# A change to a kernel

A Trainium2 kernel in Tile. Each change is traced through the code before it is run; then its result is given, and at the end why.

## The inputs

From the reference program:

~~~python
D_MODEL = 1024
BATCH = 1
SEQ = 512
DEPTH = 1
D_MIX = D_MODEL
HEAD_DIM = 64
ATTN_HEADS = (D_MIX // 2) // HEAD_DIM
ATTN_DIM = ATTN_HEADS * HEAD_DIM
CONV_DIM = D_MIX - ATTN_DIM
CONV_K = 3
IDX_HEADS = 8
IDX_DIM = 64
IDX_SCALE = (IDX_DIM ** -0.5) * (IDX_HEADS ** -0.5)
TOPK_KEYS_MAX = 256
QUERY_BLOCK = 128
ROPE_THETA = 500000.0
ROPE_DIM = HEAD_DIM // 4
N_EXPERTS = 64
TOP_K_EXPERTS = 8
EXPERT_DIM = 256
SHARED_DIM = 256
ROUTED_SCALE = 2.5
DISPATCH_BLOCK = 128
EPS = 1e-6
IN_SPLITS = (CONV_DIM, CONV_DIM, CONV_DIM, ATTN_DIM, ATTN_DIM, ATTN_DIM,
             IDX_HEADS * IDX_DIM, IDX_DIM, IDX_HEADS)
IN_COLS = sum(IN_SPLITS)
DEPTH_2 = 2
CHUNK = 64
Q_BLOCK = 128
N_MIXERS = 2
N_A = (DEPTH_2 + 1) // 2
N_B = DEPTH_2 // 2
MLA_HEADS = 8
MLA_NOPE = 128
MLA_ROPE = 64
MLA_V = 128
MLA_Q_RANK = 384
MLA_KV_RANK = 256
MLA_IN = MLA_Q_RANK + MLA_KV_RANK + MLA_ROPE
ROPE_THETA_2 = 10000.0
DIFF_HEADS = 8
DIFF_HEAD_DIM = 64
DIFF_V = 2 * DIFF_HEAD_DIM
def setup_inputs(seed=0):
    out = dict(first_inputs(seed))
    for name, value in second_inputs(seed + 1).items():
        if name != "x":
            out[name + "_2"] = value
    return out
def setup_inputs(seed=0):
    import zlib
    import numpy as np
    out = dict(_drawn_inputs(seed))
    spreads = {}
    factors = {'q_norm_g': 8.0,
     'k_norm_g': 8.0,
     'kidx_norm_g': 5.12,
     'mla_g_q_2': 8.0,
     'mla_g_kv_2': 8.0,
     'diff_lam_k1_2': 2.908,
     'diff_lam_q2_2': 56.472,
     'diff_lam_k2_2': 200.0,
     'diff_g_sub_2': 70.75}
    for name, (base, spread) in spreads.items():
        noise = np.random.default_rng([zlib.crc32(name.encode()), seed]).standard_normal(out[name].shape)
        drawn = base * np.exp(spread * noise) if base else spread * noise
        out[name] = __import__('jax').numpy.asarray(drawn.astype(out[name].dtype))
    for name, factor in factors.items():
        out[name] = (out[name] * factor).astype(out[name].dtype)
    return out
~~~

## The kernel

This version passes the check below. Parts that the changes do not touch are left out, as marked.

~~~python
import math
from contextlib import ExitStack, contextmanager
import numpy as np
import concourse.bass as bass
import concourse.tile as tile
from concourse import mybir
from concourse.bass import IndirectOffsetOnAxis
from concourse._compat import with_exitstack
F32 = mybir.dt.float32
F32R = mybir.dt.float32r
BF16 = mybir.dt.bfloat16
I32 = mybir.dt.int32
AF = mybir.ActivationFunctionType
OP = mybir.AluOpType
AX = mybir.AxisListType
PSUM = bass.MemoryType.PSUM
DRAM = bass.MemoryType.DRAM
S = 512
D = 1024
NT = 4
HEADS = 8
NE = 64
CAP = 128
DFF = 2816
ALPHA = 4.0 ** 0.25
LAMBDA_INIT = 0.8 - 0.6 * math.exp(-0.3)
# ... lines 27 to 32 stand in the diff
NR=3; RQ=3; RV=2
NF=7
BU=1
ADA='aaaaaaaa'
# ... lines 37 to 60 left out
class _Stream:
    def __init__(self, k, jobs, raw=4, ahead=1):
        self.k, self.jobs = k, jobs
        self.raw, self.ahead = raw, ahead
# ... lines 65 to 98 left out
    def _split(self):
        i = self.ns
        kind = self.jobs[i][1]
        if kind:
            t, n, v = self.rawt.pop(i)
            H, L = self.k.slot(F32R, "wh"), self.k.slot(F32R, "wl")
# ... lines 105 to 118 left out
    def get(self, joint=False):
# ... lines 120 to 133 left out
        H, L, n, v = self.hl.pop(i)
# ... lines 135 to 156 left out
class _K:
    def __init__(self, ctx, tc, a, out):
# ... lines 159 to 162 left out
        self.work = ctx.enter_context(tc.tile_pool(name="work", bufs=4))
        self.psum = ctx.enter_context(tc.tile_pool(name="psum", bufs=8, space=PSUM))
        self.dram = ctx.enter_context(tc.tile_pool(name="dram", bufs=1, space=DRAM))
# ... lines 166 to 170 left out
    def slot(self, dt=F32, name="s", shape=None):
        t = self.heap.tile([128, 2048], dt, name=name, tag="h")
        return t
    def ps(self):
        return self.psum.tile([128, 512], F32, name="b", tag="b")
    def sm(self, shape, name, dt=F32, bufs=None):
        return self.small.tile(shape, dt, name=name, bufs=bufs)
    def t2k(self, name="t2k"):
        return self.work.tile([128, 512], F32, name=name, tag="t2k")
# ... lines 180 to 183 left out
    def split(self, H, L, x, scale=None):
        nc = self.nc
        if scale is None:
            nc.scalar.activation(H, x, AF.Copy)
            nc.vector.tensor_tensor(out=L, in0=x, in1=H.bitcast(F32), op=OP.subtract)
        else:
            nc.scalar.activation(H, x, AF.Copy, scale=scale)
            nc.vector.scalar_tensor_tensor(L, x, scale, H.bitcast(F32), op0=OP.mult, op1=OP.subtract)
    def mm3(self, ps, s, m, start, stop):
        mm = self.nc.tensor.matmul
        mm(ps, s[0], m[1], start=start, stop=False)
        mm(ps, s[1], m[0], start=False, stop=False)
        mm(ps, s[0], m[0], start=False, stop=stop)
# ... lines 197 to 199 left out
        V = self.nc.vector
# ... lines 201 to 222 left out
    def bcast_row(self, ap, n, name, pool=None, eng=None):
        t = (pool or self.const).tile([128, n], F32, name=name)
        src = bass.AP(tensor=ap.tensor, offset=ap.offset, ap=[[0, 128], [1, n]])
        (eng or self.nc.scalar).dma_start(out=t, in_=src)
        return t
    def trs(self, H, L, srcs, scale=None):
        n = len(srcs)
        ps = self.ps()
# ... lines 231 to 242 left out
    def proj(self, hT, nk, tiles, n=512, hook=None, w=None):
        ps = [self.ps() for _ in range(NT)]
# ... lines 245 to 256 left out
    def by_tile(self, part, done, early=()):
# ... lines 258 to 260 left out
        for tt in range(NT):
            pss = part(tt)
# ... lines 263 to 294 left out
        w, ps = self.head.pop(0)
        self.cols(xT, w, ps, slice(256, 512))
        return ps
    def chunks(self, name, n):
        t = {}
        def f(kc, cnt=1):
# ... lines 301 to 303 left out
            H, L = t[j]
# ... lines 305 to 310 left out
        for tt in range(NT):
# ... lines 312 to 318 left out
    def tok_tiles(self, name):
        t = [self.slot(F32, name) for _ in range(2)]
        return lambda tt: t[tt // 2][:, (tt % 2) * 1024:(tt % 2) * 1024 + 1024]
# ... lines 322 to 332 left out
    def plan_attn(self):
        head = self.plan_win(3072)
        j = self.plan_ada([2, 0]) + head[:1] + self.plan_ada([3, 1])
        first = head[1:] + self.plan_win(3584, 72) + self.plan_win(2048) + self.plan_win(1536)
        first += self.plan_win(2560)
        rest = self.plan_ada([8, 9, 6, 7, 4, 5, 10, 11])
# ... lines 339 to 346 left out
        V = self.nc.vector
# ... lines 348 to 351 left out
        V.tensor_tensor(out=A, in0=t[:, :, 0:16], in1=bc(cc), op=OP.mult)
        V.tensor_tensor(out=B[:, :, 0:8], in0=t[:, :, 8:16], in1=bc(ss[:, 0:8]), op=OP.mult)
        V.tensor_tensor(out=B[:, :, 8:16], in0=t[:, :, 0:8], in1=bc(ss[:, 8:16]), op=OP.mult)
        V.tensor_tensor(out=t[:, :, 0:16], in0=A, in1=B, op=OP.add)
    def rope_tables(self):
        nc, V = self.nc, self.nc.vector
# ... lines 358 to 364 left out
        V.tensor_tensor(out=ang, in0=pf[:, :, None].to_broadcast([128, NT, 8]),
                        in1=inv[:, None, :].to_broadcast([128, NT, 8]), op=OP.mult)
# ... lines 367 to 370 left out
        r, rest = ang, 2 * math.pi
# ... lines 372 to 385 left out
        V.tensor_tensor(out=ra, in0=ra, in1=r, op=OP.max)
# ... lines 387 to 396 left out
    def heads_T(self, dst, ps, g=None, scale=None):
        nc, V = self.nc, self.nc.vector
# ... lines 399 to 406 left out
        def put(tt, t):
            H, L = dst(0, 4)
            q = slice(tt * 128, tt * 128 + 128)
            self.trs(H[:, :, q], L[:, :, q], [t[:, c * 128:c * 128 + 128] for c in range(4)], scale)
        for tt in range(NT):
# ... lines 412 to 428 left out
    def attn_block(self):
        nc, V, a, st = self.nc, self.nc.vector, self.a, self.st
# ... lines 431 to 434 left out
        st.raw, st.ahead = 2, 1
        st.pump(0)
        X = self.tok_tiles("x")
        xin = a["x"][0].rearrange("(t p) d -> p t d", p=128)
        for tt in range(NT):
# ... lines 440 to 449 left out
        st.raw = 6
# ... lines 451 to 453 left out
        for tt in range(NT):
# ... lines 455 to 477 left out
        def turn(n):
            for tt in range(NT):
                H, L = hT(4 * n, 4)
# ... lines 481 to 515 left out
        self.A2, self.gate2 = rows[1][:, :1024], rows[1][:, 1024:]
        todo = [8, 9, 6, 7, 4, 5, 10, 11]
        wait = []
        def ada_sum():
            n, t = wait.pop(0)
# ... lines 521 to 542 left out
        def ada_work():
            for i, n in enumerate(todo):
# ... lines 545 to 574 left out
                wait.append((n, t))
# ... lines 576 to 623 left out
        work = lambda qt: wk[:, (qt - 1) * 512:(qt - 1) * 512 + (qt + 1) * 128]
# ... lines 625 to 671 left out
        st.raw = RQ
        self.todo.insert(0, self.heads_T(qT, self.proj(hT, 8, (0, 4), hook=ada_feed), gain["q_norm_g"], gcol["q_norm_g"]))
        st.raw = RV
        vt = self.chunks("v", 4)
        ps = self.proj(hT, 8, (0, 4), hook=ada_feed)
        for tt in range(NT):
# ... lines 678 to 713 left out
        st.raw, st.ahead = 2, 1
# ... lines 715 to 724 left out
        def value(h, pT):
# ... lines 726 to 731 left out
            H, L = mixa(h // 2)
# ... lines 733 to 749 left out
        st.raw, st.ahead = 3, 1
# ... lines 751 to 807 left out
        for _ in fill or ():
            pass
    def soft_exp(self, ps, nk, name, bufs):
        nc, V = self.nc, self.nc.vector
        nm = self.sm([128, 1], "nm", bufs=4)
        V.tensor_reduce(nm, ps[:, :nk], AX.X, OP.max, negate=True)
        p = self.sm([128, 512], name, bufs=bufs)
        sm = self.sm([128, 1], "sum", bufs=6)
        nc.scalar.activation(p[:, :nk], ps[:, :nk], AF.Exp, bias=nm, accum_out=sm)
        return p, sm
    def attend(self, heads, logits, value, fill=None, n=0, bufs=3, ready=None):
        V = self.nc.vector
# ... lines 820 to 822 left out
        def B(h, qt):
            pr[h, qt] = self.soft_exp(lg.pop((h, qt)), (qt + 1) * 128, "p", bufs)
# ... lines 825 to 830 left out
        def E(h, qt):
            if qt == 0:
                pT[h] = [self.slot(F32R, x).rearrange("p (a b) -> p a b", b=512) for x in ("pth", "ptl")]
            self.place(pT[h], qt, pr.pop((h, qt))[0])
        def F(h, qt):
            if qt == NT - 1:
                value(h, pT.pop(h))
        self.pipeline([(h, qt) for h in heads for qt in range(NT)], [(A, 0), (B, 1), (C, 2), (F, 4), (E, 3)], fill, n, ready)
    def to_T1(self, X, hT, tt):
        for j in range(2):
            H, L = hT(4 * j, 4)
            q = slice(tt * 128, tt * 128 + 128)
            self.trs(H[:, :, q], L[:, :, q],
                     [X(tt)[:, (4 * j + i) * 128:(4 * j + i) * 128 + 128] for i in range(4)])
    def moe_units(self):
        cap = lambda r: next(c for e, c in CAPS if r < e)
        u = [((r,), (128,)) for r in range(FIX)]
# ... lines 848 to 857 stand in the diff
            for m in range(len(ranks)):
                ops.append(("up", u, m))
                if q:
                    ops.append(q.pop(0))
            q += [("down", u, m) for m in range(len(ranks))]
        return ops + q
    def plan_moe(self):
# ... lines 865 to 871 left out
        def weight(nms, k, r, ks):
            def f():
                if r < FIX:
                    v = [a[nm][0, r].rearrange("(p k) n -> p k n", k=k)[:, ks] for nm in nms]
                else:
                    if r not in regs:
                        regs[r] = self.nc.sync.value_load(self.perm[0:1, r:r + 1], min_val=0, max_val=NE - 1)
                    v = [a[nm][0, bass.ds(regs[r], 1)].rearrange("e (p k) n -> p (e k) n", k=k)[:, ks] for nm in nms]
                return v if len(v) > 1 else v[0]
            return f() if r < FIX else f
        ops = self.moe_ops()
        for i, (op, u, m) in enumerate(ops):
            r = units[u][0][m]
            if op == "up":
                j += [(weight(("w1", "w3"), 8, r, slice(4 * h, 4 * h + 4)), True) for h in range(2)]
                if i == 1:
                    j.append((kp(a["ws2"][0], 2), True))
            else:
                j.append((weight(("w2",), 2, r, slice(0, 2)), None))
        return j
    def moe_begin(self, hT):
        q = slice(0, 256)
        def f():
            self.st.raw, self.st.ahead = 4, 1
# ... lines 896 to 904 left out
    def moe_consts(self):
        nc, V, a, P = self.nc, self.nc.vector, self.a, self.outer
        tmp = self.t2k()
        io = tmp[:, 0:256].bitcast(I32)
        nc.gpsimd.iota(io, pattern=[[1, 256]], base=0, channel_multiplier=0)
        self.iota_b = P.tile([128, 256], BF16, name="iota_b")
# ... lines 911 to 915 left out
        self.before = P.tile([128, 128], BF16, name="before")
        V.tensor_scalar(self.before, self.iota_b[:, :128], self.pid, None, OP.is_gt)
        self.ident_b = P.tile([128, 128], BF16, name="ident_b")
# ... lines 919 to 935 left out
        self.idc = P.tile([128, NT, 3], BF16, name="idc")
        V.tensor_copy(self.idc[:, :, 0], self.pid.to_broadcast([128, NT]))
        for tt in range(NT):
            V.memset(self.idc[:, tt, 1:2], float(tt * 128))
        V.memset(self.idc[:, :, 2:3], 1.0)
        self.acc = self.dram.tile([S + CAP, D], F32, name="acc")
    def moe_pads(self):
        nc, V = self.nc, self.nc.vector
# ... lines 944 to 948 left out
        w, n, ps = self.head[i]
# ... lines 950 to 952 left out
    def moe_block(self, hT, h2d, x1d):
        nc, V, a, st = self.nc, self.nc.vector, self.a, self.st
        st.raw, st.ahead = MOE_RAW, 0
        late = slice(256, 512)
        self.moe_cols(hT, 0, late)
        units = self.moe_units()
        blocks = [(ranks, b, rows) for ranks, nb in units for b, rows in enumerate(nb)]
        NB = len(blocks)
        iota_b, pid, before, ident_b, ones = self.iota_b, self.pid, self.before, self.ident_b, self.ones
        rb, tie, evb, slot_row, idc = self.rb, self.tie, self.evb, self.slot_row, self.idc
        ms = self.slot(F32, "ms")
        dummy = self.sm([128, 1], "dummy", bufs=1)
        nc.scalar.activation(dummy, pid, AF.Sigmoid)
        rt = self.t2k()[:NE]
        nc.scalar.activation(rt, self.head[0][2][:NE], AF.Copy)
        st.pump(st.ns)
        st.more()
        acc = self.acc
        Mb = self.const.tile([128, NT, NE], BF16, name="Mb")
        Mp = self.const.tile([128, NT, NE], BF16, name="Mp")
        pos = self.const.tile([128, NT, NE], F32, name="pos")
        pos_b = self.const.tile([128, NT, NE], BF16, name="pos_b")
# ... lines 975 to 978 left out
        self.perm = self.const.tile([1, NE], I32, name="perm")
        ig = self.const.tile([128, NB], I32, name="ig")
        isc = self.const.tile([128, NB], I32, name="isc")
        isc2 = self.const.tile([64, NB], I32, name="isc2")
        gt = self.const.tile([128, NB], F32, name="gt")
        def pack(v, g, tmp):
            rest = g
            for i in range(3):
                V.tensor_copy(v[:, :, :, i], rest)
                if i < 2:
                    r2 = tmp[i]
                    V.tensor_tensor(out=r2, in0=rest, in1=v[:, :, :, i], op=OP.subtract)
                    rest = r2
        def tables(c, ig, is_):
            n = c.shape[1]
            tk = self.sm([128, 8], "tk")[:, :n]
            nv = self.sm([128, 8], "nv")[:, :n]
            V.tensor_tensor(out=tk, in0=c[:, :, 0], in1=c[:, :, 1], op=OP.add)
            V.tensor_scalar(nv, c[:, :, 2], -1.0, 1.0, OP.mult, OP.add)
            V.scalar_tensor_tensor(ig, nv, 4096.0, tk, op0=OP.mult, op1=OP.add)
            V.scalar_tensor_tensor(is_, nv, slot_row, tk, op0=OP.mult, op1=OP.add)
        def gates(c, gt):
# ... lines 1001 to 1012 stand in the diff
                                in0=iota_b[:, None, b * 128:b * 128 + w].to_broadcast([128, NT, w]),
                                in1=pos_b[:, :, r + m:r + m + 1].to_broadcast([128, NT, w]), op=OP.is_equal)
        def cut(i):
            return max(c for c in cuts if c <= i), min(c for c in cuts if c > i)
        def table_step(i):
# ... lines 1018 to 1022 left out
            for tt in range(NT):
                nc.tensor.matmul(pend[0][:, (i - lo) * 3:(i - lo) * 3 + 3], masks[i][:, tt], idc[:, tt],
# ... lines 1025 to 1027 left out
            if i + 1 == hi:
# ... lines 1029 to 1031 left out
                tables(c[:, :n], ig[:, lo:hi], isc[:, lo:hi])
                V.tensor_copy(isc2[:, lo:hi], isc[64:, lo:hi])
                if lo:
                    gate_end(i, pend[0])
# ... lines 1036 to 1041 stand in the diff
            for tt in range(NT):
                nc.tensor.matmul(ps[:, o:o + 3 * n], P[:, tt], vals[:, tt, r:r + n].rearrange("p n c -> p (n c)"),
                                 start=tt == 0, stop=tt == NT - 1)
        def gate_end(i, ps):
            lo, hi = cut(i)
            n = hi - lo
            c = self.sm([128, 8, 3], "tg")
            src = ps[:, 32:80].rearrange("p (n c) -> p n c", c=6)
            V.tensor_copy(c[:64, :n], src[:64, :n, 0:3])
            x = lo
            while x < hi:
                y = x
                while y < hi and len(blocks[y][0]) == len(blocks[x][0]):
                    y += 1
                s = 3 * (len(blocks[x][0]) - 1)
                V.tensor_copy(c[64:, x - lo:y - lo], src[64:, x - lo:y - lo, s:s + 3])
                x = y
            gates(c[:, :n], gt[:, lo:hi])
        nt = [0]
        def table_upto(n):
            while nt[0] < min(n, NB):
                table_step(nt[0])
                nt[0] += 1
        def gather(x, idx):
            nc.gpsimd.indirect_dma_start(out=x, out_offset=None, in_=h2d,
                                         in_offset=IndirectOffsetOnAxis(ap=idx, axis=0),
                                         bounds_check=S - 1, oob_is_err=False)
        def scatter(o, idx):
            nc.gpsimd.indirect_dma_start(out=acc, out_offset=IndirectOffsetOnAxis(ap=idx, axis=0),
                                         in_=o, in_offset=None, compute_op=OP.add)
        xg = self.tok_tiles("xg")
        ng = [0]
        def gather_upto(n):
            while ng[0] < min(n, NB):
                i = ng[0]
                table_upto(min(c for c in cuts if c > i))
                ranks, _, rows = blocks[i]
                rows += 64 * (len(ranks) - 1)
                gather(xg(i % 4)[:rows], ig[:rows, i:i + 1])
                ng[0] += 1
        te = lambda x: x.rearrange("p (t e) -> p t e", e=NE)
        def route():
# ... lines 1084 to 1087 left out
            sc, bz, wk, _ = [te(ms[:, i * 256:i * 256 + 256]) for i in range(4)]
# ... lines 1089 to 1167 left out
        def shared():
# ... lines 1169 to 1175 left out
            def act(f, pg, pu):
                sg = self.t2k()
                nc.scalar.activation(sg, pg, AF.Silu)
                V.tensor_tensor(out=sg, in0=sg, in1=pu, op=OP.mult)
                self.split(*sT(f), sg)
# ... lines 1181 to 1189 left out
        def shared_down():
# ... lines 1191 to 1193 left out
            for tt in range(NT):
                q = slice(tt * 128, tt * 128 + 128)
                o = sh[:, (tt % 2) * 1024:(tt % 2) * 1024 + 1024]
                for n in range(2):
                    ps = self.ps()
                    c = slice(n * 512, n * 512 + 512)
                    for f in range(2):
                        H, L = sT(f)
# ... lines 1202 to 1208 left out
        work = shared()
        for j, n in enumerate(route()):
# ... lines 1211 to 1213 left out
            for _ in range(n):
                next(work, None)
        for _ in work:
            pass
        def xpose(x):
            t = self.slot(F32R, "xet")
            xv = x.rearrange("p (d k) -> p k d", k=8)
            for j in range(2):
                self.trs(t[:, j * 512:j * 512 + 512].rearrange("p (a b) -> p a b", b=128),
                         t[:, 1024 + j * 512:1536 + j * 512].rearrange("p (a b) -> p a b", b=128),
                         [xv[:, 4 * j + i] for i in range(4)])
            r = lambda t: t.rearrange("p (a b) -> p a b", b=128)
            return r(t[:, :1024]), r(t[:, 1024:])
        def up(ps, xT, w, half):
            o = ps.rearrange("p (m n) -> p m n", m=2)
            for kk in range(4):
                kc = 4 * half + kk
                self.mm3(o, (xT[0][:, kc], xT[1][:, kc]), (w[0][:, :, kk], w[1][:, :, kk]), kc == 0, kc == 7)
        def act(sg, ps, rows):
            nc.scalar.activation(sg[rows, :256], ps[rows, :256], AF.Silu)
            V.tensor_tensor(out=sg[rows, 256:], in0=sg[rows, :256], in1=ps[rows, 256:], op=OP.mult)
        def act_t(sg):
            av = sg[:, 256:].rearrange("p (f k) -> p k f", k=2)
            t = self.small.tile([128, 256], F32, name="aet", bufs=4)
            ps = self.ps()
            for f in range(2):
                self.tr(ps[:, f * 128:f * 128 + 128], av[:, f])
            nc.scalar.activation(t, ps[:, :256], AF.Copy)
            return t
        def down(aT, w, gate, o, rows):
            for n in range(2):
                ps = self.ps()
                c = slice(n * 512, n * 512 + 512)
                for f in range(2):
                    nc.tensor.matmul(ps, aT[:, f * 128:f * 128 + 128], w[:, f, c], start=f == 0, stop=f == 1)
                if n:
# ... lines 1250 to 1255 stand in the diff
        st.raw, st.ahead = LR, LA
        ops = self.moe_ops()
        xT, sgs, aTs, outs, ready = {}, {}, {}, {}, []
        half = []
        def transpose_in(u):
            if u < len(units):
                for b in range(first[u], first[u + 1]):
                    xT[b] = xpose(xg(b % 4))
        def acts(u, m, pss):
            ranks, nb = units[u]
            rows = slice(64 * m, 64 * m + 64) if len(ranks) > 1 else slice(0, 128)
            if m == 0:
                sgs[u] = [self.t2k("sg") for _ in nb]
            for sg, ps in zip(sgs[u], pss):
                act(sg, ps, rows)
            if m + 1 == len(ranks):
                ready.append(u)
        def acts_t():
            for u in ready:
                aTs[u] = [act_t(sg) for sg in sgs.pop(u)]
            ready.clear()
        def overflow():
            W = 96
# ... lines 1279 to 1286 left out
            for (e, c0), (_, c1) in zip(CAPS, CAPS[1:]):
# ... lines 1288 to 1292 left out
            cn = self.sm([NE, 4], "cn", bufs=1)
            V.tensor_copy(cn, psq[:NE, 0:4])
            fl = self.sm([NE, NB4], "fl", bufs=1)
# ... lines 1296 to 1301 stand in the diff
            tot = self.sm([128, NB4 + 1], "tot", bufs=1)
            V.memset(tot, 0.0)
            for b in range(NB4):
                V.tensor_tensor(out=tot[:, b + 1:b + 2], in0=tot[:, b:b + 1], in1=psf[:, NB4 + b:NB4 + b + 1], op=OP.add)
            pl = self.sm([NE, NB4], "pl", bufs=1)
# ... lines 1307 to 1313 stand in the diff
            V.tensor_copy(col[:, 0], cn[:, 2:3].to_broadcast([NE, 128]))
            V.tensor_copy(col[:, 1], pid[:NE].to_broadcast([NE, 128]))
# ... lines 1316 to 1321 stand in the diff
                                     start=b == 0, stop=b == NB4 - 1)
            ll = self.const.tile([128, 3, W + 1], F32, name="ll")
            V.memset(ll, 0.0)
            V.tensor_copy(ll[:, :, 0:W], lst[:, 0:3 * W].rearrange("p (a b) -> p a b", b=W))
            li = self.const.tile([128, 1], I32, name="li")
            nov = self.const.tile([128, 1], I32, name="nov")
# ... lines 1328 to 1342 stand in the diff
                for tt in range(NT):
                    nc.scalar.dma_start(out=X(tt), in_=x1d[tt * 128:tt * 128 + 128])
                self.mla_consts()
            if op == "up":
                bs = range(first[u], first[u + 1])
                table_upto(min(nt[0] + 2, ng[0] + 10))
                for i in range(nt[0], min(nt[0] + 2, ng[0] + 12, NB)):
# ... lines 1350 to 1352 left out
                pss = [self.ps() for _ in bs]
                for b, ps in zip(bs, pss):
                    up(ps, xT[b], w, 0)
                acts_t()
                w = st.get(True)
                for b, ps in zip(bs, pss):
                    up(ps, xT[b], w, 1)
                if m + 1 == len(ranks):
                    transpose_in(u + 1)
                    gather_upto(first[min(u + 2, len(units))] + 3)
                acts(u, m, pss)
            else:
                if u in ready:
# ... lines 1366 to 1371 stand in the diff
                        if not half:
                            t = self.slot(F32, "eo")
                            half.extend([t[:, 1024:], t[:, :1024]])
                        outs[u].append(half.pop())
                for b, n in enumerate(nb):
# ... lines 1377 to 1458 stand in the diff
        self.row(t[:, D:], b, l * D, D)
        return t[:, :D], t[:, D:]
    def ln_half(self, X, lst, tt, n):
        if n == 0:
            lst[tt] = self.sm([128, 2, 6], "ln_st", bufs=4)
        self.nc.vector.bn_stats(lst[tt][:, n], X(tt)[:, n * 512:n * 512 + 512])
    def ln(self, y, st, g, b):
        V = self.nc.vector
# ... lines 1467 to 1469 left out
        V.scalar_tensor_tensor(y, y, mv[:, 0:1], g, op0=OP.subtract, op1=OP.mult)
        V.scalar_tensor_tensor(y, y, r, b, op0=OP.mult, op1=OP.add)
    def ln_done(self, X, rows, add, out):
        hT, save = out
        lst = {}
        def half(tt, ps, n):
            add(tt, ps, n)
            self.ln_half(X, lst, tt, n)
        def f(tt, *pss):
            for i, ps in enumerate(pss):
                half(tt, ps, 2 - len(pss) + i)
            self.ln(X(tt), lst[tt], *rows)
# ... lines 1482 to 1488 left out
    def reload(self, d):
        Y = self.tok_tiles("y")
        for tt in range(NT):
# ... lines 1492 to 1494 left out
        V = self.nc.vector
# ... lines 1496 to 1499 left out
    def out_proj(self, mix, X, rows, out, early):
        V = self.nc.vector
# ... lines 1502 to 1504 left out
        _, done = self.ln_done(X, rows, add, out)
        ws = [self.st.get() for _ in range(2)]
        self.by_tile(lambda tt: [self.part(mix, self.ps(), tt, [(4, w)]) for w in ws], done, [early] if early else ())
    def rope_f(self, t, tab):
        V = self.nc.vector
        G = t.shape[1]
        A = self.t2k()[:, :G * 64].rearrange("p (g d) -> p g d", d=64)
        bc = lambda x: x[:, None, :].to_broadcast([128, G, x.shape[1]])
        V.tensor_tensor(out=A[:, :, 0:32], in0=t[:, :, 32:64], in1=bc(tab[:, 64:96]), op=OP.mult)
        V.tensor_tensor(out=A[:, :, 32:64], in0=t[:, :, 0:32], in1=bc(tab[:, 96:128]), op=OP.mult)
        V.tensor_tensor(out=t, in0=t, in1=bc(tab[:, 0:64]), op=OP.mult)
        V.tensor_tensor(out=t, in0=t, in1=A, op=OP.add)
    def plan_mla(self):
# ... lines 1518 to 1522 left out
        j.append((uq[:, :, :, 128:192], True))
        for i in range(4):
            hs = slice(2 * i, 2 * i + 2)
            j.append(([uq[:, :, hs, 0:128], uk[:, :, hs, :]], True))
        return j + self.plan_sq(a["mla_w_o_2"][0])
    def mla_consts(self):
        nc, a = self.nc, self.a
        gq = self.slot(F32, "gq")
        self.row(gq[:, 0:384], a["mla_g_q_2"], 0, 384)
        self.row(gq[:, 384:640], a["mla_g_kv_2"], 0, 256)
        tab = gq[:, 640:1152].rearrange("p (t n) -> p t n", n=128)
        nc.scalar.dma_start(out=tab, in_=a["rope_m"])
        cm = gq[:, 1152:1280]
        nc.scalar.dma_start(out=cm, in_=a["cmask"])
        self.mla_c = gq, tab, cm
    def mla_block(self, prep, xT, xd, out, early):
        nc, V, a, st = self.nc, self.nc.vector, self.a, self.st
        st.raw, st.ahead = 3, 0
        gq, tab, cm = self.mla_c
        cmr = self.const.tile([128, 128], F32R, name="cmr")
        cT4 = self.chunks("ct", 4)
        ck = self.slot(F32R, "ck").rearrange("p (a b) -> p a b", b=512)
        def cT(kc, cnt=1):
            if kc < 4:
                return cT4(kc, cnt)
# ... lines 1548 to 1552 left out
        def compress(tt, ps, ps2):
            sv = self.sm([128, 4], "mla_sv")
            for i, src in enumerate((ps[:, 0:384], ps[:, 384:512], ps2[:, 0:128])):
                j = self.t2k()
                nc.scalar.activation(j[:, :src.shape[1]], src, AF.Square, accum_out=sv[:, i:i + 1])
# ... lines 1558 to 1560 left out
            t, t2 = self.t2k(), self.t2k()
# ... lines 1562 to 1569 left out
            for c0, src, n in ((0, t, 4), (4, t2, 2)):
                H, L = cT(c0, n)
                self.trs(H[:, :, q], L[:, :, q], [src[:, i * 128:i * 128 + 128] for i in range(n)])
# ... lines 1573 to 1575 left out
        st.ahead = 1
        for tt in range(NT):
# ... lines 1578 to 1582 left out
                self.mm3(ps, (xH[:, q], xL[:, q]), (wH[:, kc % 4], wL[:, kc % 4]), kc == 0, kc == 7)
            for kc in range(8):
                xH, xL = xT(kc)
                self.mm3(ps2[:, :192], (xH[:, q], xL[:, q]), (wc[0][:, kc], wc[1][:, kc]), kc == 0, kc == 7)
            if tt < NT - 2:
                prep(tt + 2)
            if tt == 1:
                st.more()
                V.tensor_copy(cmr, cm)
            self.tick()
            self.todo.append(compress(tt, ps, ps2))
            self.tick()
        self.drain()
        krH, krL = cT(5)
        cur = {}
        def project(hp):
            qd, kd, vd = [self.slot(F32R, n) for n in ("qd", "kd", "vd")]
            wq, wk = st.get()
            for j in range(2):
# ... lines 1602 to 1604 left out
                self.split(qd[:, j * 512:j * 512 + 512], qd[:, 1024 + j * 512:1536 + j * 512], p, scale)
# ... lines 1606 to 1609 left out
                self.split(kd[:, j * 512:j * 512 + 512], kd[:, 1024 + j * 512:1536 + j * 512], p)
                yield
            for tt in range(NT):
# ... lines 1613 to 1618 left out
                self.split(vd[:, tt * 256:tt * 256 + 256], vd[:, 1024 + tt * 256:1280 + tt * 256], p[:, :256])
# ... lines 1620 to 1623 left out
        def rotate(tt, ps):
            t = self.t2k()
            nc.scalar.activation(t, ps, AF.Copy)
# ... lines 1627 to 1629 left out
            H, L = qrT(0, 4)
# ... lines 1631 to 1633 left out
        for tt in range(NT):
# ... lines 1635 to 1642 left out
        for _ in project(0):
# ... lines 1644 to 1646 left out
        def logits(h, qt):
            qd, kd, _ = cur[h // 2]
# ... lines 1649 to 1667 left out
        X = []
# ... lines 1669 to 1674 left out
        st.raw, st.ahead = 1, 1
        self.attend(range(HEADS), logits, value, fill(), 0.8, ready=lambda h, qt: h // 2 in cur)
        st.raw, st.ahead = 3, 1
        X, = X
# ... lines 1679 to 1693 left out
    def ffn_block(self, l, X, xT, out, early):
        nc, V, a, st = self.nc, self.nc.vector, self.a, self.st
        st.raw, st.ahead = 4, 1
        st.more()
        rows = self.ln_rows(a["ln_ffn_g_2"], a["ln_ffn_b_2"], l)
        for half, (f0, f1) in enumerate(((0, 6), (6, 11))):
            nf = 2 * (f1 - f0)
            aT = self.chunks("at", nf)
# ... lines 1702 to 1707 left out
            for f in range(f1 - f0):
                gs = []
                for i in range(2):
                    if half == f == 0:
                        pss = self.begun(xT)
                    else:
                        w, pss = st.get(), []
                    for j in range(2):
# ... lines 1716 to 1721 left out
                        if i == 0:
                            sg = self.t2k()
# ... lines 1724 to 1736 left out
            else:
                first, done = self.ln_done(X, rows, add, out)
# ... lines 1739 to 1751 left out
    def diff_block(self, xT, xd, out, early):
        nc, V, a, st = self.nc, self.nc.vector, self.a, self.st
        st.raw, st.ahead = 3, 1
# ... lines 1755 to 1775 left out
        V.tensor_tensor(out=nl, in0=lam[:, 1:2], in1=lam[:, 0:1], op=OP.subtract)
# ... lines 1777 to 1779 left out
        def project(hp):
            qd, kd, vd = [self.slot(F32R, n) for n in ("qd", "kd", "vd")]
            for t, sc in ((qd, 0.125), (kd, None)):
                pss = self.begun(xT) if hp == 0 else None
# ... lines 1784 to 1806 left out
        lg, pr, pT, acc = {}, {}, {}, {}
        def A(h, qt):
            qd, kd, _ = cur[h // 2]
# ... lines 1810 to 1831 left out
        def E(h, qt):
            p0 = pr.pop((h, qt))[0][0]
            nk = (qt + 1) * 128
            t = self.sm([128, 2, 512], "pt", F32R)
            H, L = t[:, 0, :nk], t[:, 1, :nk]
            if qt:
                H, L = [x.rearrange("p (a b) -> p a b", b=128) for x in (H, L)]
            self.trs(H, L, [p0[:, kb * 128:kb * 128 + 128] for kb in range(qt + 1)])
            pT[h, qt] = t
# ... lines 1841 to 1863 left out
        def I(h, qt):
            if qt == NT - 1:
                t = acc.pop(h)
                H, L = mixo(h)
                self.trs(H.rearrange("p (a b) -> p a b", b=128), L.rearrange("p (a b) -> p a b", b=128),
                         [t[:, i * 128:i * 128 + 128] for i in range(NT)])
        for _ in project(0):
            pass
        X = []
# ... lines 1873 to 1877 left out
        st.raw, st.ahead = 2, 1
# ... lines 1879 to 1881 left out
        st.raw, st.ahead = 3, 1
        X, = X
# ... lines 1884 to 1892 left out
def kernel_body(ctx: ExitStack, tc: tile.TileContext, a, out):
    ctx.enter_context(tc.manual_schedule())
    k = _K(ctx, tc, a, out)
    k.st = _Stream(k, k.plan_attn() + k.plan_moe() + k.plan_mla() + k.plan_ffn(0) + k.plan_diff() + k.plan_ffn(1))
    with tc.tile_pool(name="outer", bufs=1) as k.outer:
        with k.phase():
            h2T, h2d, x1d = k.attn_block()
        with k.phase():
            X, acc = k.moe_block(h2T, h2d, x1d)
    T = [k.chunks("xt", 8) for _ in range(4)]
    d = [k.dram.tile([S, D], F32, name=f"xd{i}") for i in range(2)]
    with k.phase():
        X = k.mla_block(k.moe_sum(X, acc, T[0], d[0]), T[0], d[0], (T[1], None),
# ... lines 1906 to 1908 left out
    with k.phase():
        X = k.diff_block(T[2], d[1], (T[3], None), k.begin(T[3]))
# ... lines 1911 to 1927 left out
~~~

## The check

Each version is built for the chip and then run in the instruction-level simulator with its race detector on. The run must end, and the outputs must be finite and agree with the reference within bounds. A version can fail by a data race, a semaphore race, a deadlock, NaN or inf, wrong values, a read of memory that it has not written, or a refusal by the build. The simulator fills memory that was never written with NaN and refuses most reads of bytes that still belong to an earlier tile. Tile gives a tile its slot at its first write; tiles of one tag take their slots in the order in which the code first writes them, while other ready work may be reordered; a deadlock over slots is found when the kernel is built. The race detector takes semaphore waits and drains, with what follows from them, as order. Queue order serves between TensorE's matmuls and transposes, except in the row-tile case below; on another engine it does not order a compute instruction's write after an earlier compute instruction's read, whatever the distance. It also counts as data races, when nothing orders them, two engines on one PSUM bank and 32-partition quadrant, reads included; two matmuls from different row tiles of one tiling mode into one bank and quadrant; and two Pool instructions in which different Q7 cores both read or both write the same 16 partitions, the cores being counted from each operand's start partition. A wait on an engine's compute instruction covers its earlier compute instructions. Most reads of SBUF or PSUM bytes last written under another tensor's name are refused, padding included.

## Change 1, to the kernel above

~~~diff
--- before.py
+++ after.py
@@ -27,6 +27,8 @@
 NEG = -1e30
 SLOTS = 22
 FIX, PAIRS = 2, 16
+OVER = 40
+LATE = 3
 CAPS = ((2, 128), (5, 192), (16, 128), (24, 96), (32, 80), (50, 64), (64, 48))
 LR=9; LA=2; MOE_RAW=7
 MORE=(5,6)
@@ -848,10 +850,10 @@
         two = [((r,), (128, cap(r) - 128)) for r in range(FIX, NE) if cap(r) > 128]
         one = [((r,), (cap(r),)) for r in range(FIX, NE - 2 * PAIRS) if cap(r) <= 128]
         pairs = [((r, r + 1), (cap(r),)) for r in range(NE - 2 * PAIRS, NE, 2)]
-        rest = one[:-2] + pairs
+        rest = one[:-LATE] + pairs
         for i, x in enumerate(two):
             rest.insert(5 + i * 12, x)
-        return u + rest + one[-2:]
+        return u + rest + one[-LATE:]
     def moe_ops(self):
         ops, q = [], []
         for u, (ranks, _) in enumerate(self.moe_units()):
@@ -1001,12 +1003,19 @@
             V.tensor_tensor(out=gt, in0=c[:, :, 2], in1=c[:, :, 1], op=OP.add)
             V.tensor_tensor(out=gt, in0=gt, in1=c[:, :, 0], op=OP.add)
         cuts = [0, 2, 4] + list(range(8, NB, 8)) + [NB]
+        self.tailP, self.tail = [], []
         pend = {}
         masks = {}
         def table_mask(i):
             ranks, b, _ = blocks[i]
             r, n = ranks[0], len(ranks)
             P = masks[i] = self.small.tile([128, NT, 128], BF16, name="P", bufs=2)
+            if i >= NB - LATE:
+                V.memset(P, 0.0)
+                w = blocks[i][2]
+                V.tensor_tensor(out=P[:, :, :w], in0=iota_b[:, None, :w].to_broadcast([128, NT, w]),
+                                in1=pos_b[:, :, r:r + 1].to_broadcast([128, NT, w]), op=OP.is_equal)
+                return
             for m in range(n):
                 w = 128 // n
                 V.tensor_tensor(out=P[:, :, m * w:m * w + w],
@@ -1036,6 +1045,15 @@
         def gate_step(i, ps):
             lo, _ = cut(i)
             P = masks.pop(i)
+            if i >= NB - LATE:
+                if not self.tailP:
+                    self.tailP.append(self.slot(F32R, "ptail"))
+                pt = self.ps()
+                for tt in range(NT):
+                    q = slice(tt * 128, tt * 128 + 128)
+                    nc.tensor.matmul(pt[:, q], P[:, tt], ident_b, start=True, stop=True)
+                k = (i - NB + LATE) * 512
+                nc.scalar.activation(self.tailP[0][:, k:k + 512], pt, AF.Copy)
             ranks = blocks[i][0]
             r, n = ranks[0], len(ranks)
             o = 32 + (i - lo) * 6
@@ -1250,6 +1268,13 @@
                     nc.scalar.activation(o[rows, c], ps[rows], AF.Copy, scale=gate[rows])
                 else:
                     V.tensor_scalar(o[rows, c], ps[rows], gate[rows], None, OP.mult)
+        def down_tail(aT, w, gate, t):
+            for n in range(2):
+                ps = self.ps()
+                c = slice(n * 512, n * 512 + 512)
+                for f in range(2):
+                    nc.tensor.matmul(ps, aT[:, f * 128:f * 128 + 128], w[:, f, c], start=f == 0, stop=f == 1)
+                self.split(t[:, c], t[:, 1024 + n * 512:1536 + n * 512], ps, gate)
         first = [0]
         for _, nb in units:
             first.append(first[-1] + len(nb))
@@ -1296,6 +1321,7 @@
             flb = self.sm([NE, NB4], "flb", BF16, bufs=1)
             V.tensor_tensor(out=fl, in0=cn[:, 0:1].to_broadcast([NE, NB4]), in1=base, op=OP.is_gt)
             V.tensor_copy(flb, fl)
+            yield
             psf = self.ps()
             nc.tensor.matmul(psf[:NE, 0:NB4], before[:NE, :NE], flb, start=True, stop=True)
             nc.tensor.matmul(psf[:, NB4:2 * NB4], ones[:NE, :], flb, start=True, stop=True)
@@ -1307,7 +1333,6 @@
             V.tensor_tensor(out=pl, in0=tot[:NE, 0:NB4], in1=psf[:NE, 0:NB4], op=OP.add)
             V.scalar_tensor_tensor(pl, fl, -4096.0, pl, op0=OP.mult, op1=OP.add)
             V.tensor_scalar(pl, pl, 4096.0, None, OP.add)
-            lst = self.ps()
             tmp = self.slot(F32, "ms")[:NE].bitcast(BF16)
             oh = tmp[:, 0:NB4 * W].rearrange("p (a b) -> p a b", b=W)
             col = tmp[:, 1024:1024 + (NB4 + 2) * 128].rearrange("p (a b) -> p a b", b=128)
@@ -1316,6 +1341,8 @@
             for b in range(NB4):
                 V.tensor_scalar(oh[:, b], iota_b[:NE, :W], pl[:, b:b + 1], None, OP.is_equal)
                 V.tensor_copy(col[:, 2 + b], base[:, b:b + 1].to_broadcast([NE, 128]))
+            yield
+            lst = self.ps()
             for i in range(3):
                 for b in range(NB4):
                     nc.tensor.matmul(lst[:, i * W:i * W + W], col[:, i if i < 2 else 2 + b], oh[:, b],
@@ -1328,15 +1355,90 @@
             V.tensor_copy(li, ll[:, 0, 0:1])
             V.tensor_copy(nov, tot[:, NB4:])
             self.over = (ll, W), li, nov
+            yield
+        def overflow_loop():
+            over, li, nov = self.over
+            ll, W = over
+            nreg = nc.values_load(nov[0:1, 0:1], min_val=0, max_val=W)
+            with self.tc.For_i(0, nreg) as _:
+                ereg = nc.sync.value_load(li[0:1, 0:1], min_val=0, max_val=NE - 1)
+                wt = []
+                src = {nm: a[nm][0, bass.ds(ereg, 1)].rearrange("e (p k) n -> p (e k) n", k=k)
+                       for nm, k in (("w1", 8), ("w3", 8), ("w2", 2))}
+                for i in range(2):
+                    wv = self.slot(F32, f"ov_{i}")
+                    v = wv.rearrange("p (m k n) -> p m k n", m=2, n=256)
+                    for m, nm in enumerate(("w1", "w3")):
+                        nc.sync.dma_start(out=v[:, m], in_=src[nm][:, 4 * i:4 * i + 4])
+                    wt.append(wv)
+                wv = self.slot(F32, "ov_w2")
+                nc.sync.dma_start(out=wv.rearrange("p (k n) -> p k n", k=2), in_=src["w2"])
+                wt.append(wv)
+                oe = self.sm([128, NE], "ov_oe", bufs=1)
+                V.tensor_scalar(oe, iota_b[:, :NE], ll[:, 1, 0:1], None, OP.is_equal)
+                oeb = oe[:, None, :].to_broadcast([128, NT, NE])
+                px = self.sm([128, NT], "ov_px", bufs=1)
+                gx = self.sm([128, NT, 1], "ov_gx", bufs=1)
+                tmp = te(self.t2k()[:, :256])
+                V.tensor_tensor(out=tmp, in0=pos, in1=oeb, op=OP.mult)
+                V.tensor_reduce(px, tmp, AX.X, OP.add)
+                V.tensor_scalar(px, px, ll[:, 2, 0:1], None, OP.subtract)
+                tmp = te(self.t2k()[:, :256])
+                V.tensor_tensor(out=tmp, in0=g, in1=oeb, op=OP.mult)
+                V.tensor_reduce(gx[:, :, 0], tmp, AX.X, OP.add)
+                vx = self.sm([128, NT, 1, 3], "ov_v", BF16, bufs=1)
+                pack(vx, gx, [self.sm([128, NT, 1], "gres", bufs=2) for _ in range(2)])
+                ps = self.ps()
+                P = self.sm([128, NT, 128], "ov_P", BF16, bufs=1)
+                for tt in range(NT):
+                    V.tensor_scalar(P[:, tt], iota_b[:, :128], px[:, tt:tt + 1], None, OP.is_equal)
+                for o, v in ((0, idc), (3, vx[:, :, 0])):
+                    for tt in range(NT):
+                        nc.tensor.matmul(ps[:, o:o + 3], P[:, tt], v[:, tt], start=tt == 0, stop=tt == NT - 1)
+                ig1 = self.sm([128, 1], "ov_ig", I32, bufs=1)
+                is1 = self.sm([128, 1], "ov_is", I32, bufs=1)
+                gt1 = self.sm([128, 1], "ov_gt", bufs=1)
+                c, cg = self.sm([128, 8, 3], "tc")[:, :1], self.sm([128, 8, 3], "tg")[:, :1]
+                V.tensor_copy(c[:, 0], ps[:, 0:3])
+                V.tensor_copy(cg[:, 0], ps[:, 3:6])
+                tables(c, ig1, is1)
+                gates(cg, gt1)
+                xo = self.slot(F32, "ov_x")
+                V.memset(xo[:, :1024], 0.0)
+                gather(xo[:, :1024], ig1)
+                xTe = xpose(xo[:, :1024])
+                H, L = self.slot(F32R, "wh"), self.slot(F32R, "wl")
+                four = lambda t: t.rearrange("p (m k n) -> p m k n", m=2, n=256)
+                ps = self.ps()
+                for i in range(2):
+                    self.split(H, L, wt[i])
+                    up(ps, xTe, (four(H), four(L)), i)
+                sg = self.t2k("sg")
+                act(sg, ps, slice(0, 128))
+                aT = act_t(sg)
+                o = xo[:, 1024:]
+                down(aT, wt[2].rearrange("p (k n) -> p k n", k=2), gt1, o, slice(0, 128))
+                scatter(o, is1)
+                l2 = self.t2k()[:, 0:3 * W + 3].rearrange("p (a b) -> p a b", b=W + 1)
+                V.tensor_copy(l2, ll)
+                V.tensor_copy(ll[:, :, 0:W], l2[:, :, 1:W + 1])
+                V.tensor_copy(li, ll[:, 0, 0:1])
         transpose_in(0)
         for i, (op, u, m) in enumerate(ops):
             ranks, nb = units[u]
             if i == 2:
                 for _ in shared_down():
                     table_upto(min(nt[0] + 1, 9))
-            if i == 40:
-                overflow()
-            if i > len(ops) - 4:
+            if i == OVER:
+                late = overflow()
+            if i >= OVER:
+                next(late, None)
+            if i == OVER + 4:
+                st.raw = 2
+            if i == OVER + 8:
+                overflow_loop()
+                st.raw = LR
+            if i > len(ops) - 5:
                 st.raw = 3
             if i == len(ops) - 8:
                 X = self.tok_tiles("x1")
@@ -1366,6 +1468,13 @@
                     acts_t()
                 w = st.get()
                 rows = slice(64 * m, 64 * m + 64) if len(ranks) > 1 else slice(0, 128)
+                if first[u] >= NB - LATE:
+                    t = self.slot(F32R, "otail")
+                    self.tail.append(t)
+                    down_tail(aTs[u][0], w, gt[:, first[u]:first[u] + 1], t)
+                    if len(self.tail) == LATE - 1:
+                        self.sum_tile(0)
+                    continue
                 if m == 0:
                     outs[u] = []
                     for _ in nb:
@@ -1377,82 +1486,43 @@
                     i = first[u] + b
                     down(aTs[u][b], w, gt[:, i:i + 1], outs[u][b], rows)
                     scatter(outs[u][b][rows][:n], (isc2 if m else isc)[:n, i:i + 1])
-        over, li, nov = self.over
-        ll, W = over
-        nreg = nc.values_load(nov[0:1, 0:1], min_val=0, max_val=W)
-        with self.tc.For_i(0, nreg) as _:
-            ereg = nc.sync.value_load(li[0:1, 0:1], min_val=0, max_val=NE - 1)
-            wt = []
-            src = {nm: a[nm][0, bass.ds(ereg, 1)].rearrange("e (p k) n -> p (e k) n", k=k)
-                   for nm, k in (("w1", 8), ("w3", 8), ("w2", 2))}
-            for i in range(2):
-                wv = self.slot(F32, f"ov_{i}")
-                v = wv.rearrange("p (m k n) -> p m k n", m=2, n=256)
-                for m, nm in enumerate(("w1", "w3")):
-                    nc.sync.dma_start(out=v[:, m], in_=src[nm][:, 4 * i:4 * i + 4])
-                wt.append(wv)
-            wv = self.slot(F32, "ov_w2")
-            nc.sync.dma_start(out=wv.rearrange("p (k n) -> p k n", k=2), in_=src["w2"])
-            wt.append(wv)
-            oe = self.sm([128, NE], "ov_oe", bufs=1)
-            V.tensor_scalar(oe, iota_b[:, :NE], ll[:, 1, 0:1], None, OP.is_equal)
-            oeb = oe[:, None, :].to_broadcast([128, NT, NE])
-            px = self.sm([128, NT], "ov_px", bufs=1)
-            gx = self.sm([128, NT, 1], "ov_gx", bufs=1)
-            tmp = te(self.t2k()[:, :256])
-            V.tensor_tensor(out=tmp, in0=pos, in1=oeb, op=OP.mult)
-            V.tensor_reduce(px, tmp, AX.X, OP.add)
-            V.tensor_scalar(px, px, ll[:, 2, 0:1], None, OP.subtract)
-            tmp = te(self.t2k()[:, :256])
-            V.tensor_tensor(out=tmp, in0=g, in1=oeb, op=OP.mult)
-            V.tensor_reduce(gx[:, :, 0], tmp, AX.X, OP.add)
-            vx = self.sm([128, NT, 1, 3], "ov_v", BF16, bufs=1)
-            pack(vx, gx, [self.sm([128, NT, 1], "gres", bufs=2) for _ in range(2)])
-            ps = self.ps()
-            P = self.small.tile([128, NT, 128], BF16, name="P", bufs=2)
-            for tt in range(NT):
-                V.tensor_scalar(P[:, tt], iota_b[:, :128], px[:, tt:tt + 1], None, OP.is_equal)
-            for o, v in ((0, idc), (3, vx[:, :, 0])):
-                for tt in range(NT):
-                    nc.tensor.matmul(ps[:, o:o + 3], P[:, tt], v[:, tt], start=tt == 0, stop=tt == NT - 1)
-            ig1 = self.sm([128, 1], "ov_ig", I32, bufs=1)
-            is1 = self.sm([128, 1], "ov_is", I32, bufs=1)
-            gt1 = self.sm([128, 1], "ov_gt", bufs=1)
-            c, cg = self.sm([128, 8, 3], "tc")[:, :1], self.sm([128, 8, 3], "tg")[:, :1]
-            V.tensor_copy(c[:, 0], ps[:, 0:3])
-            V.tensor_copy(cg[:, 0], ps[:, 3:6])
-            tables(c, ig1, is1)
-            gates(cg, gt1)
-            gather(xg(0), ig1)
-            xTe = xpose(xg(0))
-            H, L = self.slot(F32R, "wh"), self.slot(F32R, "wl")
-            four = lambda t: t.rearrange("p (m k n) -> p m k n", m=2, n=256)
-            ps = self.ps()
-            for i in range(2):
-                self.split(H, L, wt[i])
-                up(ps, xTe, (four(H), four(L)), i)
-            sg = self.t2k("sg")
-            act(sg, ps, slice(0, 128))
-            aT = act_t(sg)
-            o = wt[0][:, :1024]
-            down(aT, wt[2].rearrange("p (k n) -> p k n", k=2), gt1, o, slice(0, 128))
-            scatter(o, is1)
-            l2 = self.t2k()[:, 0:3 * W + 3].rearrange("p (a b) -> p a b", b=W + 1)
-            V.tensor_copy(l2, ll)
-            V.tensor_copy(ll[:, :, 0:W], l2[:, :, 1:W + 1])
-            V.tensor_copy(li, ll[:, 0, 0:1])
+                if first[u] + len(nb) == NB - LATE and m + 1 == len(ranks):
+                    self.X, self.E = X, self.tok_tiles("ar")
+                    for tt in range(NT):
+                        nc.sync.dma_start(out=self.E(tt), in_=acc[tt * 128:tt * 128 + 128])
         return X, acc
     def moe_sum(self, X, acc, xT, xd):
-        E = self.tok_tiles("ar")
-        for tt in range(NT):
-            self.nc.sync.dma_start(out=E(tt), in_=acc[tt * 128:tt * 128 + 128])
+        pss = {}
+        def share(tt):
+            pss[tt] = [self.ps() for _ in range(2)]
+            for n, ps in enumerate(pss[tt]):
+                k = 0
+                for b, t in enumerate(self.tail):
+                    P = self.tailP[0][:, b * 512 + tt * 128:b * 512 + tt * 128 + 128]
+                    for o in (1024, 0):
+                        self.nc.tensor.matmul(ps, P, t[:, o + n * 512:o + n * 512 + 512], start=k == 0,
+                                              stop=k == 2 * len(self.tail) - 1)
+                        k += 1
         def prep(tt):
             V = self.nc.vector
-            V.tensor_tensor(out=E(tt), in0=E(tt), in1=self.gate2, op=OP.mult)
-            V.tensor_tensor(out=X(tt), in0=X(tt), in1=E(tt), op=OP.add)
+            if tt not in pss:
+                share(tt)
+            if tt:
+                self.sum_tile(tt)
+            for n, ps in enumerate(pss.pop(tt)):
+                c = slice(n * 512, n * 512 + 512)
+                e = self.E(tt)[:, c]
+                V.tensor_tensor(out=e, in0=ps, in1=self.gate2[:, c], op=OP.mult)
+                V.tensor_tensor(out=X(tt)[:, c], in0=X(tt)[:, c], in1=e, op=OP.add)
             self.nc.scalar.dma_start(out=xd[tt * 128:tt * 128 + 128], in_=X(tt))
             self.to_T1(X, xT, tt)
+        share(0)
+        share(1)
         return prep
+    def sum_tile(self, tt):
+        V, X, E = self.nc.vector, self.X, self.E
+        V.tensor_tensor(out=E(tt), in0=E(tt), in1=self.gate2, op=OP.mult)
+        V.tensor_tensor(out=X(tt), in0=X(tt), in1=E(tt), op=OP.add)
     def ln_rows(self, g, b, l):
         t = self.slot(F32, "lnrow")
         self.row(t[:, :D], g, l * D, D)
~~~

### Trace

**1. Hunks in order.**
- Constants: `OVER = 40`, `LATE = 3`.
- `moe_units`: three single units, not two, go last.
- `cuts` and `table_mask`: empty lists `tailP` and `tail`; late masks are zeroed and then compared over `w` columns. Tag "P", bufs 2.
- `gate_step`: one heap slot "ptail", a PSUM tile `pt`, four matmuls, one ScalarE copy.
- `down_tail`: two PSUM tiles and a split into an F32R slot.
- `overflow`: becomes a generator with three yields; `lst` is allocated later.
- `overflow_loop`: the `For_i` moves from the end to op 48, with a new slot "ov_x" and a new tag "ov_P".
- Op loop: `st.raw` changes, tail branch, early load of `acc` into `self.E`.
- `moe_sum` and `sum_tile`: tail matmuls are added, and the sum is split.

**2. Units and blocks.** `CAPS` gives 192 rows for ranks 2 to 4, 128 for 5 to 15, 96 for 16 to 23, and 80 for 24 to 31. `two` has 3 units, `one` has 27 (ranks 5 to 31), `pairs` has 16. With the 2 fixed units that makes 48 units and NB = 2 + 6 + 27 + 16 = 51. The tail is ranks 29, 30, 31 at blocks 48, 49, 50, with 80 rows each. `cuts` ends 40, 48, 51, so `NB - LATE` = 48 coincides with a cut. `gate_end` for the tail runs at i = 50.

**3. Op order.** There are 64 ups and 64 downs, 128 ops. The queue is two deep through the pairs, so the end reads: 120 up T1, 121 down (pair, 0), 122 up T2, 123 down (pair, 1), 124 up T3, then 125, 126, 127 for downs T1, T2, T3. `X` is made at `len(ops) - 8` = 120. The load of `acc` is guarded by `first[u] + len(nb) == NB - LATE and m + 1 == len(ranks)`: 47 + 1 = 48 with m = 1, hence op 123, after `X` exists. Could a scatter follow that load? Ops 125 to 127 take the `continue` before any scatter, and the overflow loop ended at op 48. `acc` is a tracked DRAM tile, so the load waits for the scatters.

**4. Tail mask and its transpose.** `V.memset(P, 0.0)` fills all 512 columns, then columns 0 to 79 of each token tile are compared. `matmul(pt[:, q], P[:, tt], ident_b, start=True, stop=True)` yields [slot, token]. Four `start=True` groups share one bank; does a later one harm an earlier? The Trainium skill's PSUM page says a first matmul clears bits and not data, and nothing here accumulates. Offsets k are 0, 512, 1024, ending at 1536 of 2048. The operands are both BF16, and `ident_b` is [128, 128].

**5. Rows 80 to 127 of a tail block.** The gather fills `xg(i % 4)[:80]`. The remaining rows hold earlier gathers of the same tile, or the zeros of `nc.gpsimd.memset(xg(i), 0.0)` where those gathers skipped a row (48, 49, 50 map to xg 0, 1, 2, where the gathers of blocks 0, 1, 2 cover 128 rows). They are written and finite. Their gates come from zero mask columns, so they are 0, and `tailP` is zero there as well. No double count arises with the overflow list: previously rows past 80 were dropped at the scatter; now the mask drops them.

**6. `down_tail`.** `split(t[:, c], t[:, 1024 + n * 512:...], ps, gate)`: ScalarE writes H from PSUM, then VectorE reads the same bank together with H. Do the two engines collide on the bank? The VectorE instruction consumes H, so it waits. Only one of its tensor inputs is PSUM. Halves n = 0 and 1 fill all 2048 columns of "otail". `aTs[u]` at op 127: `if u in ready` calls `acts_t()`. For T1 and T2, `acts_t` inside op 124 produced them. `gt[:, 48:51]` is filled by `gate_end`.

**7. `moe_sum`.** `share` uses P as [slot, token] and `t` as [slot, 512], six matmuls per bank, `stop` at k = 5, so the output is [token, column]. H and L are both added. Tile 0 was summed at op 126, when `len(self.tail) == 2`; `if tt:` skips it later, so each tile is summed once. In `prep`, `e` is overwritten only after `sum_tile` has added E to X. `in0=ps` with `gate2` in SBUF is a legal operand pair. At the start four PSUM tiles are live; `prep(tt + 2)` requires 0 and 1 to be done before the loop. Within the loop 2 for the current projection, perhaps 2 for a pending `compress`, 2 for share and 1 for a transpose make 7 of 8.

**8. Overflow generator.** i = 40 runs to the first yield, 41 to the second, 42 sets `self.over`. The loop reads it at 48. `late` was earlier `slice(256, 512)`; does a closure see the new value? `shared` is exhausted before the op loop and `shared_down` at i = 2, so neither can run after op 40. Names in `overflow_loop` (`pos`, `g`, `idc`, `pack`, `xpose`) were reached from the same scope before, and none of the outer ones it reads is assigned inside.

**9. The loop body at op 48.** Op 48 is the down of unit 23, and op 47 was the up of unit 24, a single block (the two-block units sit at 7, 19 and 31). One t2k "sg" is pending out of 4; the loop's `tmp`, `sg` and `l2` follow one another. "aet" has one live out of 4. `xo[:, :1024]` is zeroed before the bounded gather, so skipped rows are written. `o` is fully written by `down`, then scattered. "ov_P" keeps the loop from needing a slot of tag "P", whose 2 slots prepared masks can hold; it adds 1 KiB to a pool whose total cannot be formed.

**10. Heap slots.** Loop slots: ov_0, ov_1, ov_w2, ov_x, xet, wh, wl, which is 7. From op 44 `raw` is 2; ops 44 to 47 consume 6 jobs of at most 9. About 3 raw, 4 split, xg 2, the gate row 1, xet 1 and eo 1 make 12, so about 19 of 22. Near op 120, `tailP` adds one slot beside X (2) and gq (1) while `raw` is 9. At op 123 E adds two, but both xg slots are finished by then (last transpose at op 122). `raw` falls to 3 from op 124, one op earlier than before, ahead of the three "otail" slots. The stream's limits lie in lines left out, so the count near op 120 cannot be closed exactly.

**11. Weighing.** Indexing, masks, single counting and lifetimes close on printed lines. The riskiest new access is the load of `acc` at op 123, closed by the `continue` that leaves no later scatter. The remaining doubt is heap pressure from `tailP` at op 120, which would be a slot deadlock at build. No printed line shows it, so a pass is forecast.

Verdict before the run: it passes the check (chance of passing: 73 in 100).

### Result

The version deadlocked.

~~~text
DeadlockException: Deadlock detected!
Tile t2k_6634 (needed by I-6601, BassTileLoopBlock from kernel.py::1363) is waiting for a slot of tag 't2k' (without tag= or offset=, a tile's tag is its name) of pool 'work' (bufs=4); only 1 of that tag's slots is held (by sg_6584), but this control-flow block can't start until as many are free as its body uses.
If the tiles on a line above must be live at the same time, raise bufs= for their tag or give some of them another tag.
  line 1994, in kernel: with tile.TileContext(nc) as tc:
~~~

## Trying a fix

The message says that the `For_i` block cannot start until as many slots of tag `t2k` are free as its body uses; bufs is 4 and `sg_6584` holds one. The body writes four such tiles: `tmp` twice, `sg` and `l2`. Step 9 counted the pending "sg" but let the four follow one another from the remaining slots, whereas the block asks for all four at entry. Op 47 ran the up of unit 24, and `acts` left `sgs[24]` unread. Its reader `acts_t()` comes only in op 49, after the loop that the change moved to `i == OVER + 8`. At the old place, after all ops, none was pending. The tile has to be read before the loop; calling `acts_t()` there does so without more space.

~~~diff
--- before.py
+++ after.py
@@ -1437,4 +1437,5 @@
                 st.raw = 2
             if i == OVER + 8:
+                acts_t()
                 overflow_loop()
                 st.raw = LR
~~~

`acts_t()` transposes unit 24's "sg", clears `ready`, and frees all four `t2k` slots. Op 49's call then finds nothing. Tag "aet" holds units 23 and 24, and the body needs one more, of 4. The body takes seven PSUM tiles of 8 if `trs` takes one each, which is tight. The heap estimate of step 10, 12 held plus 7, stays under 22 but rests on left-out stream lines. A second slot shortage there is the main risk. Chance of passing: 66 in 100.

The patched version deadlocked.

~~~text
DeadlockException: Deadlock detected!
Tile xtl_10090 (needed by I-10097, InstTensorTensor from kernel.py::190) is waiting for a slot of tag 'h' of pool 'heap' (bufs=22); all of that tag's slots are held by ar_9927, ar_9928, gq_9776, otail_10003, otail_9966, otail_9981, ptail_7744, row1_417, wh_10065, wh_9977, wh_9999, wl_10000, wl_10066, wl_9978, wraw_10055, wraw_10059, wraw_10069, x1_9770, x1_9771, xth_10080, xth_10089, xtl_10081.
If the tiles on a line above must be live at the same time, raise bufs= for their tag or give some of them another tag.
  line 1995, in kernel: with tile.TileContext(nc) as tc:
~~~

### A second try, on top of the first

The first shortage is gone; the new message shows one over tag `h` that it hid. All 22 slots are held and `xtl_10090`, the last of the four for `T[0]`, needs one: `ar` 2, `otail` 3, `ptail`, `row1`, `gq`, `x1` 2, weights 6, `wraw` 3, `xth` and `xtl` 3. The change added `ptail` and three `otail`, four slots that live until `share(3)` inside `prep(3)`, while `ar` serves as scratch until then. `xtl_10090` is written earlier. Step 10 stopped its count before this point. The names' numbers suggest that the three `wraw` are likely loaded in `mla_block` under `st.raw` 3. A repair has to give back four: finish the `ar` sums first, take scratch from `t2k`, and hold raw weights to one until `prep(3)` is behind.

~~~diff
--- before.py
+++ after.py
@@ -1509,13 +1509,13 @@
             if tt not in pss:
                 share(tt)
-            if tt:
-                self.sum_tile(tt)
             for n, ps in enumerate(pss.pop(tt)):
                 c = slice(n * 512, n * 512 + 512)
-                e = self.E(tt)[:, c]
+                e = self.t2k()
                 V.tensor_tensor(out=e, in0=ps, in1=self.gate2[:, c], op=OP.mult)
                 V.tensor_tensor(out=X(tt)[:, c], in0=X(tt)[:, c], in1=e, op=OP.add)
             self.nc.scalar.dma_start(out=xd[tt * 128:tt * 128 + 128], in_=X(tt))
             self.to_T1(X, xT, tt)
+        for tt in range(1, NT):
+            self.sum_tile(tt)
         share(0)
         share(1)
@@ -1609,5 +1609,5 @@
     def mla_block(self, prep, xT, xd, out, early):
         nc, V, a, st = self.nc, self.nc.vector, self.a, self.st
-        st.raw, st.ahead = 3, 0
+        st.raw, st.ahead = 1, 0
         gq, tab, cm = self.mla_c
         cmr = self.const.tile([128, 128], F32R, name="cmr")
@@ -1659,4 +1659,5 @@
                 prep(tt + 2)
             if tt == 1:
+                st.raw = 3
                 st.more()
                 V.tensor_copy(cmr, cm)
~~~

Two `ar` and two `wraw` slots offset the four new ones: 22 held becomes 18, and with `xtl_10090` 19, which leaves three for the compressed tiles should they be written before `prep(3)`. Each tile is still summed once; each `t2k` scratch is read at once. The stream's left-out lines must honour a limit of 1, as `attend` already relies on, and `st.more()` must refill. Values and races of the tail have not yet run, so doubt remains. Chance of passing: 64 in 100.

The patched version passed the check.

The pass confirms both slot shortages closed; the patch was not run on a chip. It cures them, giving up the spread of the tile sums over `prep` and two early raw loads. "has to give back four" is not shown: the message stops at the first missing slot. The first of the two `ar` tiles serves as scratch only until `prep(1)`, not until `prep(3)`. In the first try, "has to be read before the loop" is too strong: the message also allows a larger `bufs` or another tag. Which loads `st.raw` withholds rested on left-out stream lines.

## Why change 1 failed

The message gives the first rule: a control-flow block waits at entry for as many free slots of a tag as its body uses, and here the four `t2k` tiles, though written one after another, needed more than the three slots left. The second rule is plain: tiles of one tag live together must fit `bufs`, and here the tail tiles outlive the op loop into `prep`.

On a chip. The build stops while the instructions are being ordered, so no program exists and nothing reaches a chip.

The trace in hindsight. Step 9 stood at the right place and closed it wrongly: "the loop's `tmp`, `sg` and `l2` follow one another" treats the loop body as straight code, and it lists three names where `self.t2k` is called four times.

Step 6 is also false in part. T1's `aTs` entry comes from `acts_t()` in op 122, and only T2's from op 124.

Steps 10 and 11 feared the tag of the second shortage, but at the wrong place. The heap did not run out near op 120: the build with only the first try's patch got past it and stopped later, at the `T[0]` tiles written in `prep`. Step 10 named `tailP`, E and the three "otail" slots, but did not carry them into `moe_sum`, where they meet the "xt" slots and the next block's weights. Step 7 walked through that part and counted only PSUM. Step 11's statement that lifetimes close on printed lines therefore fails twice, for unit 24's "sg" across the loop and for the tail's slots beyond the op loop.

To carry over. When a `For_i` is moved into running code, add for each tag the slots its body uses and those held across it, and compare the sum with `bufs`; tiles written in turn can each take a slot, as the four did here. When new tiles outlive their phase, carry the count on to their last reader.
